# A change to a kernel

A Trainium2 kernel in raw Bass. Each change is traced through the code before it is run; then its result is given, and at the end why.

## The inputs

From the reference program:

~~~python
D_MODEL = 1024
BATCH = 1
SEQ = 256
DEPTH = 2
HEAD_DIM = 64
N_RET = 6
N_NSA = 6
N_KV = 2
HPG = N_NSA // N_KV
N_GM = 4
GM_DIM = 64
RET_W = N_RET * HEAD_DIM
NSA_W = N_NSA * HEAD_DIM
GM_W = N_GM * GM_DIM
MIX_W = RET_W + NSA_W + GM_W
RET_CHUNK = 128
CMP_LEN = 32
CMP_STRIDE = 16
SEL_BLOCK = 64
N_SEL = 16
WINDOW = 512
Q_BLOCK = 128
GM_CHUNK = 128
N_BUCKETS = 32
MAX_DISTANCE = 128
ROPE_THETA = 10000.0
D_FF = -(-8 * D_MODEL // (3 * 256)) * 256
SPLIT_SIZES = (RET_W, RET_W, RET_W, RET_W, NSA_W, 3 * 2 * N_KV * HEAD_DIM, 3 * N_NSA, 2 * GM_W)
IN_W = sum(SPLIT_SIZES)
EPS = 1e-6
BIG = 1e9
NEG = -1e30
DEPTH_2 = 1
D_MIX = D_MODEL
GLA_WIDTH = D_MIX // 2
S5_WIDTH = D_MIX - GLA_WIDTH
GLA_HEADS = 4
GLA_DV = GLA_WIDTH // GLA_HEADS
GLA_DK = GLA_DV // 2
GLA_LOWRANK = 16
GLA_TAU = 16.0
GLA_CHUNK = 64
S5_CH = 16
S5_GROUPS = S5_WIDTH // S5_CH
S5_STATE = 64
DT_MIN = 1e-3
DT_MAX = 1e-1
N_EXPERTS = 32
TOP_K = 4
D_FF_2 = D_MODEL
SWIGLU_ALPHA = 1.702
SWIGLU_LIMIT = 7.0
def setup_inputs(seed=0):
    out = dict(first_inputs(seed))
    for name, value in second_inputs(seed + 1).items():
        if name != "x":
            out[name + "_2"] = value
    return out
def setup_inputs(seed=0):
    import zlib
    import numpy as np
    out = dict(_drawn_inputs(seed))
    spreads = {}
    factors = {'nsa_q_gain': 8.0,
     'nsa_k_gain': 8.0,
     'gm_b': 3.543,
     'mix_post_g_2': 3.163,
     'ffn_post_g_2': 4.708,
     'b_alpha_2': 2.954,
     'gla_norm_g_2': 3.2,
     's5_lambda_re_2': 200.0,
     's5_lambda_im_2': 2.74,
     's5_log_dt_2': 2.872,
     's5_b_re_2': 13.504,
     's5_b_im_2': 10.036,
     's5_c_re_2': 3.508,
     's5_c_im_2': 3.536,
     's5_glu_b_2': 8.0,
     'router_b_2': 4.303,
     'exp_b_gu_2': 8.0,
     'exp_b_down_2': 8.0}
    for name, (base, spread) in spreads.items():
        noise = np.random.default_rng([zlib.crc32(name.encode()), seed]).standard_normal(out[name].shape)
        drawn = base * np.exp(spread * noise) if base else spread * noise
        out[name] = __import__('jax').numpy.asarray(drawn.astype(out[name].dtype))
    for name, factor in factors.items():
        out[name] = (out[name] * factor).astype(out[name].dtype)
    return out
~~~

## The kernel

This version passes the check below. Parts that the changes do not touch are left out, as marked.

~~~python
from contextlib import ExitStack
import numpy as np
import concourse.bass as bass
from concourse import mybir
F32 = mybir.dt.float32
I32 = mybir.dt.int32
U32 = mybir.dt.uint32
ALU = mybir.AluOpType
ACT = mybir.ActivationFunctionType
AX_X = mybir.AxisListType.X
P = 128
T, TT = 256, 2
D, KC = 1024, 8
DEPTH = 2
# ... lines 15 to 17 left out
HD, NH = 64, 6
# ... lines 19 to 32 left out
NCMP = 15
WIN_BUCKETS = 32
PC_ATTN, PC_FFN, PC_QG, PC_KG, PC_GB, PC_PE, PC_WS, PC_W2 = 0, 8, 16, 17, 20, 24, 56, 568
PC_N = 568 + 128
K_ID, K_GAIN, K_FLIP, K_COS, K_SIN, K_DEC, K_TRI = 0, 128, 136, 264, 328, 392, 392 + 6 * 256
# ... lines 38 to 42 left out
K_ALL = K_EM + 128
# ... lines 44 to 50 left out
Q_GG = 802 + 1024
Q_N = Q_GG + 2
ENDS_AT = 64
DT, MAG, ANG, SIN_, COS_, T1, T2, ABR, ABI, FRE, FIM, GLB = (slice(16 * i, 16 * i + 16) for i in range(12))
# ... lines 55 to 103 left out
    def to(self, ins, sem, value):
        ins.then_inc(sem, 1)
        self.eng.wait_ge(sem, value)
# ... lines 107 to 110 left out
        assert self.n == self.steps, ("links in the loop", self.n, self.steps)
        self.base, self.n = self.start + trips * self.steps, 0
def attention_loads():
    return [("win", n) for n in range(5)] + [("cw1", 0)] + [("win", n) for n in range(5, WIN_BLOCKS)] + [("wout", n) for n in range(2)]
# ... lines 115 to 121 stand in the diff
    DOWN_ORDER += [(_j, which) for which in (FIRST, SECOND, SIXTH, FIFTH, FOURTH, THIRD, SEVENTH)]
DOWN_ORDER += [(DN_SLOTS - 2, which) for which in (FIRST, SECOND, SIXTH, FIFTH, THIRD)]
DOWN_ORDER += [(DN_SLOTS - 1, which) for which in (FIRST, SIXTH, SECOND, FIFTH, THIRD)]
DOWN_ORDER += [(_j, which) for which in (SEVENTH, FOURTH) for _j in (DN_SLOTS - 2, DN_SLOTS - 1)]
# ... lines 126 to 128 left out
def first_plan():
    blocks = [("gu", i) for i in range(FF_BLOCKS)] + [("dn", j) for j in range(DN_SLOTS)]
    due = [(max(0.0, k - LAYER_RING + 1.0), key) for k, key in enumerate(blocks) if k >= 2]
    for h in range(HALVES):
        over = next(b for b in range(len(CHUNKS)) if sum(CHUNKS[:b + 1]) >= 4 * (h - 1)) if h >= 2 else -1.0
        due.append((over + 0.7, ("ada", h)))
    return blocks[:2] + [("params", 0)] + [key for _, key in sorted(due, key=lambda one: one[0])]
def last_plan():
    keys = [("gu", 0), ("gu", 1), ("params", 1)] + [("gu", i) for i in range(2, FF_BLOCKS)] + [("dn", j) for j in range(DN_SLOTS)]
# ... lines 138 to 158 left out
PLACE, LOADS_BEFORE = place_loads()
USES_BEFORE = [n + (0, 0, 1, 1, 2, 2)[s] for s, n in enumerate(LOADS_BEFORE)]
SUMS_BEFORE = USES_BEFORE[3] + 2
def counts_before(steps):
    at, out = 0, {}
    for name, n in steps:
        out[name] = at
        at += n
    return out
# ... lines 168 to 171 left out
def slot_done(l, j):
    return max(down_done(l, j, which) for which in DOWN_BANK)
def sums_of(l, j):
# ... lines 175 to 181 stand in the diff
    ("n_hd_1", 4), ("u_ed", 1), ("al_d", 1), ("al_b", 1), ("al_q", 1), ("sc_d", 2), ("st_d", 1), ("go_d", 2), ("s5_d", 1), ("w_x2_0", 2), ("w_x2_1", 2), ("w_h1", 1),
    ("m_ch", 1), ("m_top", 1), ("m_gd", 1), ("m_cnt", 1), ("m_tab", 1), ("r_done", 2)])
def program(nc, a, out, scratch):
    ctx = ExitStack()
    with ctx:
# ... lines 187 to 190 left out
        mega = sb("mega", [P, 4096 * RING + TT * D + TT * IN_W])
        ring = mega[:, 0:4096 * RING].rearrange("p (s n) -> p s n", s=RING)
        x = sb("x", [P, TT, D])
        xn = mega[:, 4096 * RING:4096 * RING + TT * D].rearrange("p (t d) -> p t d", t=TT)
# ... lines 195 to 200 left out
        tenth = sb("tenth", [P, 4096])
        par = sb("par", [P, PC_N])
        bm = sb("bm", [P, NH, T])
        K = sb("K", [P, K_ALL])
        tmp = sb("tmp", [P, 1536])
        st = sb("st", [P, 256])
# ... lines 207 to 217 left out
        S = [ws[:, 2048 + 384 * i:2432 + 384 * i] for i in range(4)]
# ... lines 219 to 228 left out
        ident = K[:, K_ID:K_ID + P]
        bm_rows = bm[:, :, :].rearrange("p h t -> p (h t)")
        pf = proj[:, :, :].rearrange("p t c -> p (t c)")
        blf = late[:, 13 * T:13 * T + 4 * NCMP * 16]
# ... lines 233 to 240 left out
        tsums = ((pf[:, 3072:3584], pf[:, 3584:4096], blf[:, 0:512], pf[:, 5924:6436]),
                 (K[:, K_DEC:K_DEC + 512], K[:, K_DEC + 512:K_DEC + 1024], tmp[:, 512:1024], tmp[:, 1024:1536]))
        tsums = [[m.rearrange("p (k t) -> p k t", k=4) for m in each] for each in tsums]
        wsums = [[area[:, 1024 * i:1024 * i + 1024] for i in range(3)] for area in (pf, ring[:, 4, :])]
# ... lines 245 to 251 stand in the diff
        def quarters(i, l):
            wt = ring[:, PLACE[("gu", i), l][0], :].rearrange("p (k n) -> p k n", k=KC)
            return [[wt[:, 4 * kh:4 * kh + 4, 256 * nh:256 * nh + 256] for nh in range(2)] for kh in range(2)]
        def down_rows(j, l):
            return pf[:, 0:2048] if (j, l) == (DN_SLOTS - 1, 1) else ring[:, PLACE[("dn", j), l][0], 0:min(4096, 1024 * (FF_TILES - 4 * j))]
# ... lines 257 to 259 left out
        def act_tiles(j, l, t, h):
            if j < DN_SLOTS - 1:
                return act_T[l][2 * j + h][:, 256 * t:256 * t + 256]
            return act_T[l][2 * j][:, 256 * t + P * h:256 * t + P * h + P]
        def act_sum(j, i):
            n = 256 if j < DN_SLOTS - 1 else P
# ... lines 266 to 276 left out
        g_row = pf[:, 2048:4096]
        gate_rows = tenth[:, 0:2048]
        p2 = pf[:, 4096:4096 + Q_N]
        g_ffn = K[:, K_DEC:K_DEC + 1024]
        junk = K[:, K_DEC + 1024:K_DEC + 1536]
# ... lines 282 to 288 left out
        la, lb = tTf[:, 2048:2560], tTf[:, 2560:3072]
        alr = tTf[0:16, 3072:3328]
        bmf = bm[:, :, :].rearrange("p h t -> p (h t)")
# ... lines 292 to 304 stand in the diff
        zt = [K[:, K_DEC:K_DEC + 1024].rearrange("p (a n) -> p a n", a=2), xn[:, :, 512:1024]]
        yq = tTf[:, 1024:2048]
        dtile = [t.rearrange("p (a n) -> p a n", a=2) if len(t.shape) == 2 else t for t in (bmf[:, 0:1024], xn[:, :, 0:512], xn[:, :, 0:512], ssm[:, 0:2, :])]
        gst = [K[:, K_DEC + 1024:K_DEC + 1280], K[:, K_DEC + 1280:K_DEC + 1536], tmp[:, 1024:1280]]
        glu_w = post.rearrange("p (k n) -> p k n", k=4)
        bgu = bmf[:, 1024:1536]
        mgs, mth = tmp[:, 512:1024], K[:, K_DEC + 1024:K_DEC + 1536]
# ... lines 312 to 318 left out
        xr = par[:, 0:512]
# ... lines 320 to 343 left out
        freed = [sem(f"freed{i}") for i in range(RING)]
# ... lines 345 to 361 left out
        def _(sp):
            sp.dma_start(x[:, 0, :], a["x"][0, 0:P, :]).then_inc(g.s_id, 16)
            for n, (key, l) in enumerate(LOADS):
                if key[0] == "params":
                    sp.wait_ge(g.s_wo, TT * (l + 1))
                    sp.dma_start(p2, a["params_2"]).then_inc(g.r_par, 16)
                    if l == 0:
                        sp.dma_start(c_in, a["c_row"].broadcast_to([P, D])).then_inc(g.r_row, 16)
                    else:
                        sp.dma_start(ssm.rearrange("p i n -> p (i n)"), a["ssm_matrices"]).then_inc(g.r_ssm, 16)
                        sp.dma_start(post, a["post_gains"].broadcast_to([P, 2048])).then_inc(g.r_row, 16)
# ... lines 373 to 379 left out
                if key[0] == "glu":
                    sp.wait_ge(g.p_v, len(DOWN_ORDER) * DEPTH)
                    sp.dma_start(post, a["s5_glu_w"]).then_inc(g.r_glu, 16)
                    continue
                if (key, l) not in PLACE:
                    sp.wait_ge(g.s_gd, 1)
# ... lines 386 to 388 left out
                sp.wait_ge(freed[slot], use + 1)
                src, width = source_2(key) if key[0] in ("ada", "win2", "wout2") else source(key, l)
                if n == 0:
                    sp.dma_start(ring[:, slot, 0:width // 2], src[:, 0:width // 2]).then_inc(g.r_ssm, 16)
                    sp.dma_start(x[:, 1, :], a["x"][0, P:2 * P, :]).then_inc(g.s_x, 16)
                    sp.dma_start(ring[:, slot, width // 2:width], src[:, width // 2:width]).then_inc(landed[slot], 16)
                    continue
                if n == LAYER_RING - 1:
                    sp.wait_ge(g.s_b0, 1)
                    sp.dma_start(scratch, brow).then_inc(g.s_b1, 16)
                    sp.dma_start(K[:, K_FLIP:K_ALL], a["constants"][:, K_FLIP:K_ALL]).then_inc(g.s_k, 16)
# ... lines 400 to 402 left out
                sp.dma_start(ring[:, slot, 0:width], src).then_inc(landed[slot], 16)
            for s in FIRST_ORDER:
                sp.wait_ge(freed[s], USES_BEFORE[s] + 1)
                sp.dma_start(slot_of(0, s), a["exp_w"][0, s]).then_inc(landed[s], 16)
            sp.wait_ge(landed[3], 16 * LOADS_BEFORE[3] + 16)
            sp.dma_start(slot_of(1, 3), a["exp_w"][1, 3]).then_inc(landed[3], 16)
            sp.wait_ge(g.pe2, PE2["gl_p"] + 1)
            sp.wait_ge(landed[0], 16 * LOADS_BEFORE[0] + 16)
            sp.dma_start(slot_of(1, 0), a["exp_w"][1, 0]).then_inc(landed[0], 16)
            sp.wait_ge(g.dve2, DVE2["s5_d"] + 1)
            sp.wait_ge(landed[2], 16 * LOADS_BEFORE[2] + 16)
# ... lines 414 to 417 left out
            sp.wait_ge(landed[1], 16 * LOADS_BEFORE[1] + 16)
# ... lines 419 to 422 left out
            for e in range(1, N_EXPERTS):
                before, done = done, items_until(e - 1)
                for s in range(4 if e == 1 else 0, RING):
                    last = (s + 2) % RING
                    sp.wait_ge(freed[last], (before if s < 4 else done) + (USES_BEFORE[last] + 1))
                    sp.wait_ge(landed[s], 16 * (e + LOADS_BEFORE[s]))
# ... lines 429 to 434 left out
        def _(act):
            link = Link(act, g.s_act)
            act.dma_start(K[:, 0:K_FLIP], a["constants"][:, 0:K_FLIP]).then_inc(g.s_id, 16)
# ... lines 438 to 441 left out
            def decay_rows(q):
                tile = dtile[q].rearrange("p a (b t) -> p a b t", b=2)
                mag = s5v[:, MAG][:, 4 * q:4 * q + 4].rearrange("p (a b) -> p a b", a=2).unsqueeze(3)
                link(nc.scalar.activation(tile, mag.broadcast_to([P, 2, 2, T]), ACT.Copy))
                link.to(nc.scalar.activation(tile[:, :, :, 0:1], mag, ACT.Copy, scale=0.0), g.u_de, q + 1)
            for l in range(DEPTH):
# ... lines 448 to 459 left out
                for t in range(TT):
                    act.wait_ge(g.s_xt, TT * l + t + 1)
                    turned(g.s_ha, TT * l, t, (K[:, K_GAIN:K_GAIN + 8], par[:, PC_ATTN:PC_ATTN + 8])[l])
                    if l == 0 and t == 0:
                        act.dma_start(par[:], a["layer_params"][0]).then_inc(g.s_par, 16)
# ... lines 465 to 467 left out
                def projected(b):
                    act.wait_ge(g.s_pj, l * 14 + 2 * b + 2)
                    act.sem_inc(freed[PLACE[("win", b), l][0]], 1)
# ... lines 471 to 482 left out
                def exps(p):
                    for i in range(2):
# ... lines 485 to 487 left out
                        link(nc.scalar.activation(s[:, 0:256], s[:, 0:256], ACT.Exp, scale=-1.0, bias=st[:, 64 + 2 * c + 1:64 + 2 * c + 2],
                                                  accum_out=st[:, 96 + 2 * c + 1:96 + 2 * c + 2]))
                        link.to(nc.scalar.activation(s[:, 256:384], s[:, 256:384], ACT.Exp, scale=-1.0, bias=st[:, 64 + 2 * c:64 + 2 * c + 1],
                                                     accum_out=st[:, 96 + 2 * c:96 + 2 * c + 1]), g.s_ex, l * 12 + c + 1)
# ... lines 492 to 554 left out
                if l + 1 < DEPTH:
                    act.dma_start(par[:], a["layer_params"][l + 1]).then_inc(g.s_par, 16)
# ... lines 557 to 564 left out
                def fast_block(i):
# ... lines 566 to 575 left out
                    act.sem_inc(freed[PLACE[("gu", i), l][0]], 1)
                    link.to(nc.scalar.activation(th_T[:, 256:512], gate_1, ACT.Tanh, scale=0.5), g.s_th, l * (2 * FF_BLOCKS - 1) + 2 * i + 1)
                if l == 0:
                    act.wait_ge(g.dve2, DVE2["c_row"] + 1)
                    link.to(nc.scalar.activation(PS[:, 6:8, :], c_row.rearrange("p (b n) -> p b n", b=2), ACT.Copy), g.act2, ACT2["c_ps"] + 1)
                else:
                    act.wait_ge(g.dve2, DVE2["u_ang"] + 1)
                    link(nc.scalar.activation(s5v[:, MAG], s5v[:, MAG], ACT.Exp))
                    link(nc.scalar.activation(s5v[:, SIN_], s5v[:, ANG], ACT.Sin))
                    link.to(nc.scalar.activation(s5v[:, COS_], s5v[:, ANG], ACT.Sin, scale=0.5), g.act2, ACT2["u_sin"] + 1)
# ... lines 586 to 588 left out
                    fast_block(i)
                def freed_down(j):
                    if (("dn", j), l) in PLACE:
                        act.wait_ge(g.p_v, slot_done(l, j))
# ... lines 593 to 601 stand in the diff
                    for j in range(DN_SLOTS - 2, DN_SLOTS):
                        freed_down(j)
            act.wait_ge(g.dve2, DVE2["x_add_0"] + 1)
            link.to(nc.scalar.activation(tTf[:, 0:1024], x[:, 0, :], ACT.Square, accum_out=st[:, 230:231]), g.act2, ACT2["n_sq"] + 1)
            act.wait_ge(g.p_v, down_done(1, DN_SLOTS - 2, SEVENTH))
            act.wait_ge(g.dve2, DVE2["n_y_0"] + 1)
# ... lines 608 to 615 stand in the diff
            act.wait_ge(g.pe2, PE2["n_t"] + 1)
# ... lines 617 to 622 stand in the diff
                    link(shifted(c, 0, 4 + c // 4, 0))
            act.wait_ge(g.pe2, PE2["n_t"] + 2)
            for c in range(4, KC):
                link.to(shifted(c, 1, 7, 0), g.act2, ACT2["n_hc"] + c - 3)
            decay_rows(1)
# ... lines 628 to 636 left out
            copied(alr, PS[0:16, 5, 0:256], g.act2, ACT2["al_e"] + 1)
# ... lines 638 to 714 left out
            act.sem_inc(freed[PLACE[("wout2", 0), 1][0]], 1)
            mixed_squares(1, 1)
            act.sem_inc(freed[PLACE[("wout2", 1), 1][0]], 1)
# ... lines 718 to 736 left out
            with act.Fori(0, items) as n:
# ... lines 738 to 744 left out
                act.sem_inc(freed[5], 1)
                nc.scalar.activation(ysb, PS[:, 2, :], ACT.Copy).then_inc(g.m_ye, 1)
            for t in range(TT):
# ... lines 748 to 751 left out
                nc.scalar.activation(tbf[:, 1024 * t:1024 * t + 1024].rearrange("p (b n) -> p b n", b=2), PS[:, 4 + 2 * t:6 + 2 * t, :], ACT.Square,
                                     accum_out=st[:, 230 + t:231 + t]).then_inc(g.m_fs, 1)
        @block.vector
        def _(v):
# ... lines 756 to 781 left out
            def chunk(n):
# ... lines 783 to 794 left out
                if c == 3:
                    v.sem_inc(freed[slot], 1)
# ... lines 797 to 810 left out
            def conditions():
                v.wait_ge(g.act2, ACT2["c_th"] + 1)
                link.to(v.scalar_tensor_tensor(c_row, c_junk, 1.0, c_in, ALU.add, ALU.mult), g.dve2, DVE2["c_row"] + 1)
            def angles():
                v.wait_ge(g.r_par, 32)
                v.wait_ge(g.act2, ACT2["u_dt"] + 1)
# ... lines 817 to 823 left out
            def cosines():
                v.wait_ge(g.act2, ACT2["u_sin"] + 1)
                link(v.tensor_tensor(s5v[:, COS_], s5v[:, COS_], s5v[:, COS_], ALU.mult))
                link.to(v.tensor_scalar(s5v[:, COS_], s5v[:, COS_], -2.0, 1.0, ALU.mult, ALU.add), g.dve2, DVE2["u_cs"] + 1)
            def state_matrices():
                link(v.tensor_tensor(s5v[:, ABR], s5v[:, MAG], s5v[:, COS_], ALU.mult))
                link(v.tensor_scalar(s5v[:, ABR], s5v[:, ABR], -1.0, None, ALU.add))
                link(v.tensor_tensor(s5v[:, ABI], s5v[:, MAG], s5v[:, SIN_], ALU.mult))
                lre, lim = p2[:, Q_LRE:Q_LRE + 16], p2[:, Q_LIM:Q_LIM + 16]
                link(v.tensor_tensor(s5v[:, T1], lre, lre, ALU.mult))
                link(v.tensor_tensor(s5v[:, T2], lim, lim, ALU.mult))
                link(v.tensor_tensor(s5v[:, T1], s5v[:, T1], s5v[:, T2], ALU.add))
                link(v.reciprocal(s5v[:, T1], s5v[:, T1]))
                link(v.tensor_tensor(s5v[:, FRE], s5v[:, ABR], lre, ALU.mult))
                link(v.tensor_tensor(s5v[:, T2], s5v[:, ABI], lim, ALU.mult))
                link(v.tensor_tensor(s5v[:, FRE], s5v[:, FRE], s5v[:, T2], ALU.add))
                link(v.tensor_tensor(s5v[:, FRE], s5v[:, FRE], s5v[:, T1], ALU.mult))
                link(v.tensor_tensor(s5v[:, FIM], s5v[:, ABI], lre, ALU.mult))
                link(v.tensor_tensor(s5v[:, T2], s5v[:, ABR], lim, ALU.mult))
# ... lines 843 to 868 stand in the diff
            for l in range(DEPTH):
                def turned(done, n, t, gain):
                    link.to(v.tensor_tensor(hT[:, 0:4, P * t:P * t + P], PS[:, 4 + 2 * t, :].rearrange("p (c m) -> p c m", c=4),
                                            gain[:, 0:4].unsqueeze(2).broadcast_to([P, 4, P]), ALU.mult), done, n + t + 1)
# ... lines 873 to 974 left out
                v.sem_inc(freed[PLACE[("cw1", 0), l][0]], 1)
# ... lines 976 to 1063 left out
                for t in range(TT):
                    aux = tmp[:, 0:384].rearrange("p (h d) -> p h d", d=HD)
# ... lines 1066 to 1068 left out
                for t in range(TT):
                    v.wait_ge(g.s_wo, TT * l + t + 1)
                    if t == 1:
                        v.sem_inc(freed[PLACE[("wout", 1), l][0]], 1)
                        v.sem_inc(freed[4], 1)
                        v.sem_inc(freed[5], 1)
# ... lines 1075 to 1133 left out
                def act_sums(j):
                    n = 4 * (DN_SLOTS * l + j)
                    a11, a12, a21, a22 = (act_tiles(j, l, t, h) for t in range(TT) for h in range(2))
                    s1, s2, s3, s4 = (act_sum(j, i) for i in range(4))
# ... lines 1138 to 1145 left out
                def first_block():
# ... lines 1147 to 1158 left out
                    else:
                        v.wait_ge(g.act2, ACT2["c_ps"] + 1)
                    v.wait_ge(g.s_gv, l + 1)
                    v.sem_inc(freed[PLACE[("gu", 0), l][0]], 1)
# ... lines 1163 to 1170 left out
                def fast_block(i):
# ... lines 1172 to 1194 left out
                    v.sem_inc(g.e_x, 1)
                    next_sums(i, (4,))
                    if i == FF_BLOCKS - 1:
# ... lines 1198 to 1205 stand in the diff
                        v.wait_ge(g.p_v, slot_done(l, j - 1))
                    act_sums(j + 1)
                    condition(FF_BLOCKS + j, 0, 1)
                    v.wait_ge(g.p_v, down_done(l, j, FIFTH))
                    down_sums(j + 1, (1, 2))
                    if j + 1 == DN_SLOTS - 1:
                        down_sums(j + 1, (3, 4))
                    condition(FF_BLOCKS + j, 1, 2)
                    if j + 1 < DN_SLOTS - 1:
                        down_sums(j + 1, (3,))
# ... lines 1216 to 1221 stand in the diff
                    def product(which):
                        v.wait_ge(g.p_v, down_done(l, DN_SLOTS - 1, which))
                        return PS[:, DOWN_BANK[which], :]
# ... lines 1225 to 1251 left out
            def first_scaled():
                v.wait_ge(g.act2, ACT2["n_sq"] + 1)
                link.to(scaled(0), g.dve2, DVE2["n_y_0"] + 1)
            summed_up(lambda t, ins: link.to(ins, g.dve2, DVE2[f"x_add_{t}"] + 1), first_scaled)
            v.wait_ge(g.act2, ACT2["n_sq1"] + 1)
            link(scaled(1))
            link.to(v.tensor_scalar(xn[:, 1, :], x[:, 1, :], st[:, 237:238], None, ALU.mult), g.dve2, DVE2["n_xn_1"] + 1)
            v.wait_ge(g.pe2, PE2["n_t"] + 2)
            for c in range(4):
                link.to(shifted(c, 1, 6, 0), g.dve2, DVE2["n_hd_1"] + c + 1)
            def rotated(q):
                er, ei = (etab[q][:, i, :].rearrange("p (a b t) -> p a b t", a=2, b=2) for i in range(2))
# ... lines 1264 to 1270 stand in the diff
                link(v.tensor_tensor(z2[q % 2].rearrange("p i (j t) -> p i j t", j=4),
                                     etab[q][:, 0, :].rearrange("p (j t) -> p j t", j=4).unsqueeze(1).broadcast_to([P, 2, 4, T]),
                                     PS[:, 0:4, :].rearrange("p j (i t) -> p i j t", i=2), ALU.mult))
                link(v.tensor_tensor(t0, ei, bi_, ALU.mult))
                link.to(v.tensor_tensor(t1, ei, br_, ALU.mult), g.u_bd, q + 1)
                link(v.tensor_tensor(zr, zr, t0, ALU.add))
                link(v.tensor_tensor(zi, zi, t1, ALU.subtract))
            def scanned(q):
                v.wait_ge(g.u_de, q + 1)
                n = 1024 if q in (0, 3) else 512
                rows = [bmf[:, 0:1024]] if q == 0 else [tbf[:, 0:1024]] if q == 3 else [xn[:, a, 0:512] for a in range(TT)]
# ... lines 1282 to 1309 left out
            v.wait_ge(g.act2, ACT2["al_l"] + 1)
# ... lines 1311 to 1314 left out
            v.wait_ge(g.act2, ACT2["al_ln"] + 1)
# ... lines 1316 to 1323 left out
            v.wait_ge(g.act2, ACT2["al_x"] + 1)
# ... lines 1325 to 1392 left out
            v.wait_ge(g.s_gd, 1)
# ... lines 1394 to 1471 left out
            with v.Fori(0, items) as n:
# ... lines 1473 to 1482 left out
                v.wait_ge(freed[3], n + SUMS_BEFORE)
# ... lines 1484 to 1507 left out
        def _(pe):
# ... lines 1509 to 1522 left out
            for s in range(LAYER_RING):
                pe.sem_inc(freed[s], 1)
# ... lines 1525 to 1530 left out
            for l in range(DEPTH):
# ... lines 1532 to 1538 left out
                def first_rows():
                    w0 = ring[:, PLACE[("win", 0), 0][0], 0:KC * WIDTH[0]].rearrange("p (k n) -> p k n", k=KC)
                    def part(t, ks):
# ... lines 1542 to 1553 left out
                    part(0, range(4, KC)).then_inc(g.s_pj, 1)
                    pe.wait_ge(g.s_hd, 2)
                    pe.wait_ge(g.s_ha, 2)
                    part(1, range(KC)).then_inc(g.s_pj, 1)
# ... lines 1558 to 1721 left out
                def mixed(t, tiles, nhs=(0, 1)):
                    for nh in nhs:
# ... lines 1724 to 1726 left out
                        if 2 in tiles and t == 1 and nh == 0:
                            ins.then_inc(freed[PLACE[("wout", 0), l][0]], 1)
# ... lines 1729 to 1797 left out
                for t in range(TT):
                    pe.wait_ge(g.s_mre, TT * l + t + 1)
                    mixed(t, (0, 1, 2)).then_inc(g.s_wo, 1)
# ... lines 1801 to 1804 left out
                def first_block():
                    wt = arrived(("gu", 0), l).rearrange("p (k n) -> p k n", k=KC)
                    for part in range(2):
# ... lines 1808 to 1818 left out
                        ins.then_inc((g.s_gu, g.s_gv)[part], 1)
# ... lines 1820 to 1824 left out
                def fast_block(i):
# ... lines 1826 to 1828 left out
                    s1, s2, s4 = sums_like(l, b11)
# ... lines 1830 to 1856 left out
                def down_product(j, which):
# ... lines 1858 to 1864 left out
                    s1, s2, s4 = down_sums_of(l, j)
                    def product(left, right):
# ... lines 1867 to 1869 left out
                        ins.then_inc(g.p_v, 1)
# ... lines 1871 to 1910 left out
            def rows(key, t, bank, ks):
                wt = landed_2(key)
                for k in ks:
                    ins = pe.matmul(PS[:, bank, :], hT[:, k, P * t:P * t + P], wt[:, k, :], start=k == 0, stop=k == KC - 1)
                return ins
# ... lines 1916 to 1920 left out
            def inputs(q):
# ... lines 1922 to 1924 left out
                for j in range(4):
                    part = slice(32 * j, 32 * j + 32)
# ... lines 1927 to 1929 left out
            def outputs(q):
# ... lines 1931 to 1933 left out
                srcs = (pp2[q % 2][:, 0, :], etab[q][:, 1, :], etab[q][:, 0, :], pp2[q % 2][:, 1, :])
# ... lines 1935 to 1939 left out
            def idle_products(n, bank):
                for _ in range(n):
                    pe.matmul(PS[:, bank, :], ident, K[:, K_ONE:K_ONE + 512], start=True, stop=True)
            pe.wait_ge(g.act2, ACT2["n_xa"] + 1)
# ... lines 1944 to 1953 stand in the diff
                pe.wait_ge(g.dve2, DVE2["n_hd_1"] + i + 1)
                pe.matmul(PS[:, 5, 0:256], w0[:, i, 0:P], hT[:, i, :], start=i == 0, stop=False)
# ... lines 1956 to 1962 stand in the diff
            columns(("win2", 0), 1, 6, 0).then_inc(g.u_p, 1)
            columns(("win2", 0), 2, 7, 0).then_inc(g.u_p, 1)
            inputs(1)
            columns(("win2", 0), 3, 6, 0).then_inc(g.u_p, 1)
            pe.wait_ge(g.u_p, 4)
            pe.sem_inc(freed[PLACE[("win2", 0), 1][0]], 1)
            wl = p2[:, Q_WL:Q_WL + 128].rearrange("p (k n) -> p k n", k=KC)
# ... lines 1970 to 1976 stand in the diff
            ins.then_inc(g.pe2, 1)
            rows(("win2", 2), 0, 4, (5, 6, 7)).then_inc(g.vo_p, 1)
            inputs(2)
            pe.wait_ge(g.vo_e, 1)
            for f in range(2):
                ins = columns(("win2", 1), f, 4, 256 * f)
            ins.then_inc(g.qk_p, 1)
            pe.wait_ge(g.dve2, DVE2["al_d"] + 1)
            for f in range(2):
                ins = columns(("win2", 1), 2 + f, 5, 256 * f)
            ins.then_inc(g.qk_p, 1)
            pe.wait_ge(g.qk_e, 1)
            pe.wait_ge(g.dve2, DVE2["u_cm"] + 1)
            outputs(0)
            pe.wait_ge(g.qk_p, 2)
            pe.sem_inc(freed[PLACE[("win2", 1), 1][0]], 1)
            inputs(3)
            rows(("win2", 2), 1, 6, range(KC)).then_inc(g.vo_p, 1)
# ... lines 1995 to 1997 left out
            pe.sem_inc(freed[PLACE[("win2", 2), 1][0]], 1)
            rows(("win2", 3), 0, 7, range(KC)).then_inc(g.vo_p, 1)
            outputs(2)
            pe.wait_ge(g.u_c, 2)
            pe.sem_inc(freed[3], 1)
# ... lines 2003 to 2015 left out
            pe.wait_ge(g.act2, ACT2["ke_e"] + 1)
# ... lines 2017 to 2022 left out
            rows(("win2", 3), 1, 6, range(KC)).then_inc(g.vo_p, 1)
            pe.wait_ge(g.vo_p, 4)
            pe.sem_inc(freed[PLACE[("win2", 3), 1][0]], 1)
# ... lines 2026 to 2033 left out
            for pair in range(2):
                for c in (1, 2, 3):
                    for h in (2 * pair, 2 * pair + 1):
                        half, part = slice(64 * (h % 2), 64 * (h % 2) + 64), slice(64 * (c % 2), 64 * (c % 2) + 64)
# ... lines 2038 to 2052 left out
            for s in (2, 4, 5):
                pe.sem_inc(freed[s], 1)
# ... lines 2055 to 2085 left out
            def logits(t):
                pe.matmul(PS[:, 2 + t, 256:288], lgT[:, t, :], K[:, K_I32:K_I32 + 32], start=True, stop=True).then_inc(g.pe2, 1)
# ... lines 2088 to 2092 left out
            pe.matmul(PS[:, 0, 0:32], ident, p2[:, Q_RB:Q_RB + 32], start=False, stop=True).then_inc(g.pe2, 1)
# ... lines 2094 to 2170 left out
            def item(n, r):
                pe.wait_ge(g.m_xge, n + 1)
                for s in range(3):
# ... lines 2174 to 2177 left out
                    ins.then_inc(freed[s], 1)
# ... lines 2179 to 2182 left out
                sums(r, 3, 1, 1).then_inc(freed[3], 1)
# ... lines 2184 to 2197 left out
                for c in range(KC):
# ... lines 2199 to 2205 left out
                    if c == 3:
                        ins.then_inc(freed[s], 1)
# ... lines 2208 to 2226 left out
        def _(pool):
            link = Link(pool, g.u_pl)
            pool.wait_ge(g.s_k, 16)
            for l in range(DEPTH):
# ... lines 2231 to 2233 left out
                cos, sin = (K[:, o:o + 64].rearrange("p (t f) -> p t f", t=TT).unsqueeze(2).broadcast_to([P, TT, 6, 32]) for o in (K_COS, K_SIN))
                aux = raux.rearrange("p (t h f) -> p t h f", t=TT, h=6)
                for i in range(2):
# ... lines 2237 to 2244 left out
                    link(pool.tensor_tensor(aux, src[:, :, :, 0, :], sin, ALU.mult))
                    link.to(pool.tensor_tensor(dst[:, :, :, 1, :], dst[:, :, :, 1, :], aux, ALU.add), g.s_rope, 2 * l + i + 1)
                if l == 0:
                    pool.wait_ge(g.s_wo, TT)
                    for u in range(1, FF_BLOCKS + 1):
                        key, m = ("gu", u) if u < FF_BLOCKS else ("dn", 0), sums_of(0, u - 1)
                        (b11, b12), (b21, b22) = quarters(u, 0) if u < FF_BLOCKS else down_quarters(0, 0)
                        s1, s2, s4 = sums_like(0, b11)
# ... lines 2253 to 2256 left out
                            pool.wait_ge(g.t_x, m)
                        link.to(pool.tensor_tensor(s1, b12, b11, ALU.subtract), g.t_w, m + 1)
                        link.to(pool.tensor_tensor(s2, b22, s1, ALU.subtract), g.t_w, m + 2)
# ... lines 2260 to 2286 stand in the diff
                    link(pool.tensor_tensor(b1, b0, cw, ALU.mult))
                    link(pool.tensor_tensor(aux, a0, sw, ALU.mult))
                    ins = pool.tensor_tensor(b1, b1, aux, ALU.add)
                    w *= 2
# ... lines 2291 to 2299 stand in the diff
                if i == 0:
# ... lines 2301 to 2310 stand in the diff
            for q in range(4):
                pool.wait_ge(g.u_sc, q + 1)
                if q >= 2:
                    pool.wait_ge(g.u_c, q - 1)
                er, ei, zr = etab[q][:, 0, :], etab[q][:, 1, :], z2[q % 2][:, 0, :]
                link(pool.tensor_tensor(pp2[q % 2][:, 0, :], er, zr, ALU.mult))
                link.to(pool.tensor_tensor(pp2[q % 2][:, 1, :], ei, zr, ALU.mult), g.u_pa, q + 2)
            rw3, rws3 = (m.rearrange("p (k e) -> p k e", k=KC) for m in (rw, rws))
            link(pool.tensor_tensor(rws3, rw3, shift_f.unsqueeze(2).broadcast_to([P, KC, 32]), ALU.mult))
            link.to(pool.tensor_tensor(rw3, rw3, gain_f.unsqueeze(2).broadcast_to([P, KC, 32]), ALU.mult), g.u_pa, 6)
# ... lines 2321 to 2324 left out
            link.to(pool.tensor_copy(g_ffn, g_row[:, 1024:2048]), g.u_pa, 7)
            link.to(pool.tensor_scalar(iota_less, K[:, K_IOTA:K_IOTA + P], -64.0, None, ALU.add), g.u_pa, 8)
            for slot in range(RING):
                pool.wait_ge(landed[slot], LOADS_BEFORE[slot] * 16 + 16)
# ... lines 2329 to 2331 left out
            with pool.Fori(1, items) as n:
                e = pool.value_load(item_i[0:1, bass.ds(n, 1)], min_val=0, max_val=N_EXPERTS - 1)
                for slot in range(RING):
                    pool.wait_ge(landed[slot], (e + LOADS_BEFORE[slot]) * 16 + 16)
# ... lines 2336 to 2356 left out
        rows = slice(64 * half, 64 * half + 64)
# ... lines 2358 to 2405 left out
        tile, rows, half = g // 8, 16 * (g % 8), 64 * (g % 2)
# ... lines 2407 to 2422 left out
~~~

## The check

Each version is built for the chip and then run in the instruction-level simulator with its race detector on. The run must end, and the outputs must be finite and agree with the reference within bounds. A version can fail by a data race, a semaphore race, a deadlock, NaN or inf, wrong values, a read of memory that it has not written, or a refusal by the build. The simulator fills memory that was never written with NaN and refuses most reads of bytes that still belong to an earlier tile.

## Change 1, to the kernel above

~~~diff
--- before.py
+++ after.py
@@ -115,7 +115,7 @@
 RING, LAYER_RING = 6, 4
 FIRST, SIXTH, FIFTH, SEVENTH, THIRD, SECOND, FOURTH = range(1, 8)
 HALVES, MODS = 12, 6
-CHUNKS = (0, 4, 3, 4, 4, 3, 4, 3, 4, 3, 2, 3, 3, 3, 3, 2, 0)
+CHUNKS = (0, 3, 3, 4, 4, 4, 3, 4, 3, 4, 2, 3, 3, 3, 3, 2, 0)
 DN_SLOTS = (FF_BLOCKS + 1) // 2
 DOWN_ORDER = [(0, which) for which in (FIRST, SECOND, FOURTH, SIXTH, FIFTH, THIRD, SEVENTH)]
 for _j in range(1, DN_SLOTS - 2):
@@ -175,7 +175,7 @@
     return 2 * ((FF_BLOCKS - 1 + DN_SLOTS) * l + j)
 PE2 = counts_before([("n_t", 2), ("al_p", 1), ("al_m", 1), ("ke_p", 1), ("sc_p", 1), ("dl_p", 1), ("o_p", 1), ("ot_p", 1), ("gl_p", 1),
     ("w_o", 4), ("w_t0", 1), ("w_lc", 1), ("w_lr0", 1), ("w_t1", 2), ("w_ls0", 1), ("w_lr1", 1), ("w_ls1", 1), ("m_rk", 1), ("m_gp", 1), ("m_bd", 1)])
-ACT2 = counts_before([("c_th", 1), ("c_ps", 1), ("u_dt", 1), ("u_sin", 1), ("n_sq", 1), ("n_xa", 1), ("n_sq1", 1), ("n_ha", 1), ("n_hb", 1), ("n_hc", 4), ("al_e", 1), ("al_l", 1), ("al_ln", 1), ("al_x", 1), ("ke_e", 1),
+ACT2 = counts_before([("c_th", 1), ("c_ps", 1), ("u_dt", 1), ("u_sin", 1), ("n_sq", 1), ("n_xa", 1), ("n_ha", 1), ("n_sq1", 1), ("n_hb", 1), ("n_hc", 4), ("al_e", 1), ("al_l", 1), ("al_ln", 1), ("al_x", 1), ("ke_e", 1),
     ("sg_t", 1), ("o_sq", 2), ("ot_e", 1), ("gl_s", 4), ("w_s1_0", 2), ("w_s2_0", 2), ("w_s1_1", 2), ("w_h0", 1), ("w_lc", 1), ("w_l0", 1), ("w_s2_1", 2), ("w_h1", 1), ("w_l1", 1),
     ("m_exp", 1), ("m_gc", 1)])
 DVE2 = counts_before([("c_row", 1), ("u_ang", 1), ("u_cs", 1), ("u_cm", 1), ("x_add_0", 1), ("n_y_0", 1), ("x_add_1", 1), ("n_xn_1", 1),
@@ -245,7 +245,7 @@
         act_T = [[tbf[:, 512 * i:512 * i + 512] for i in range(4)] + [tenth[:, 2048 + 512 * i:2560 + 512 * i] for i in range(4)] +
                  [tTf[:, 512 * i:512 * i + 512] for i in range(2)] + [tbf[:, 2048:2560]],
                  [tTf[:, 512 * i:512 * i + 512] for i in range(2)] + [ring[:, 4, 3072 + 512 * i:3584 + 512 * i] for i in range(2)] +
-                 [tenth[:, 2048 + 512 * i:2560 + 512 * i] for i in range(4)] + [tenth[:, 512 * i:512 * i + 512] for i in range(2)] + [bm_rows[:, 1024:1536]]]
+                 [tenth[:, 2048 + 512 * i:2560 + 512 * i] for i in range(4)] + [pf[:, 5924:6436], K[:, K_DEC + 1024:K_DEC + 1536]] + [bm_rows[:, 1024:1536]]]
         xnf = mega[:, 4096 * RING:4096 * RING + TT * D]
         e1, e5, e6, p16, p167 = (hTf[:, 256 * i:256 * i + 256] for i in range(5))
         gate_1 = gs_T[1][:, 0:256]
@@ -292,13 +292,13 @@
         eb, ee = bmf[:, 0:512], bmf[:, 512:1024]
         ke = bmf[:, 1024:1536].rearrange("p (t c) -> p t c", t=TT)
         vv2 = tmp[:, 0:1024].rearrange("p (t c) -> p t c", t=TT)
-        s5v, ph = blf[:, 300:492], blf[:, 500:516]
+        s5v, ph = blf[:, 300:492], blf[:, 500:532]
         mc = st[:, 120:152]
         c_in, c_junk, c_row = tmp[:, 512:1536], tenth[:, 0:1024], tenth[:, 1024:2048]
-        paux = par[:, 0:512]
         og, sgate = xn[:, :, 0:512], xn[:, :, 512:1024]
         sct = [half.rearrange("p (c t) -> p c t", c=4) for half in (par[:, 0:512], pf[:, Q_N + 4096:Q_N + 4608])]
         osq = hTf[:, 1024:2048]
+        pair_tab = [ring[:, 3 + 2 * a, :].rearrange("p (b i j t) -> p b i j t", b=2, i=2, j=4) for a in range(2)]
         etab = [ring[:, 3 + 2 * (q // 2), 2048 * (q % 2):2048 * (q % 2) + 2048].rearrange("p (i n) -> p i n", i=2) for q in range(4)]
         z2 = [ring[:, 4, 2048 * i:2048 * i + 2048].rearrange("p (i n) -> p i n", i=2) for i in range(2)]
         pp2 = [ring[:, 2, 2048 * i:2048 * i + 2048].rearrange("p (i n) -> p i n", i=2) for i in range(2)]
@@ -593,9 +593,9 @@
                         act.sem_inc(freed[PLACE[("dn", j), l][0]], 1)
                 for j in range(DN_SLOTS - 2):
                     freed_down(j)
-                    if l == DEPTH - 1 and j == 1:
-                        act.wait_ge(g.dve2, DVE2["u_cm"] + 1)
-                        decay_rows(0)
+                if l == DEPTH - 1:
+                    act.wait_ge(g.dve2, DVE2["u_cm"] + 1)
+                    decay_rows(0)
                 act.wait_ge(g.p_v, down_done(l, DN_SLOTS - 1, FIRST))
                 link.to(nc.scalar.activation(th_T, PS[:, DOWN_BANK[FIRST], :], ACT.Copy), g.s_re, 2 * l + 2)
                 if l == 0:
@@ -608,8 +608,6 @@
             link.to(nc.scalar.activation(xn[:, 0, :], x[:, 0, :], ACT.Copy, scale=st[:, 236:237]), g.act2, ACT2["n_xa"] + 1)
             act.wait_ge(g.p_v, slot_done(1, DN_SLOTS - 2))
             act.sem_inc(freed[PLACE[("dn", DN_SLOTS - 2), 1][0]], 1)
-            act.wait_ge(g.dve2, DVE2["x_add_1"] + 1)
-            link.to(nc.scalar.activation(xn[:, 1, :], x[:, 1, :], ACT.Square, accum_out=st[:, 231:232]), g.act2, ACT2["n_sq1"] + 1)
             def shifted(c, t, bank, col):
                 return nc.scalar.activation(hT[:, c, P * t:P * t + P], PS[:, bank, P * (c % 4):P * (c % 4) + P], ACT.Identity,
                                             bias=mc[:, col + c:col + c + 1], scale=mc[:, col + 8 + c:col + 9 + c])
@@ -617,6 +615,8 @@
             for c in range(KC):
                 if c == 3:
                     link.to(shifted(c, 0, 4, 0), g.act2, ACT2["n_ha"] + 1)
+                    act.wait_ge(g.dve2, DVE2["x_add_1"] + 1)
+                    link.to(nc.scalar.activation(xn[:, 1, :], x[:, 1, :], ACT.Square, accum_out=st[:, 231:232]), g.act2, ACT2["n_sq1"] + 1)
                 elif c == 7:
                     link.to(shifted(c, 0, 5, 0), g.act2, ACT2["n_hb"] + 1)
                 else:
@@ -843,26 +843,27 @@
                 link(v.tensor_tensor(s5v[:, FIM], s5v[:, FIM], s5v[:, T2], ALU.subtract))
                 link(v.tensor_tensor(s5v[:, FIM], s5v[:, FIM], s5v[:, T1], ALU.mult))
                 link(v.tensor_scalar(s5v[:, GLB][:, 0:4], p2[:, Q_GLB:Q_GLB + 4], 0.5, None, ALU.mult))
-            def output_matrices():
+            def output_matrices(part):
                 v.wait_ge(g.r_ssm, 32)
                 cre, cim = (ssm[:, i, :].rearrange("p (j m) -> p j m", j=16) for i in (2, 3))
                 fr, fi = (s5v[:, f].unsqueeze(2).broadcast_to([P, 16, 32]) for f in (FRE, FIM))
                 t1, t2 = (bmf[:, 512 * i:512 * i + 512].rearrange("p (j m) -> p j m", j=16) for i in range(2))
                 t3 = cneg.rearrange("p (j m) -> p j m", j=16)
-                link(v.tensor_tensor(t1, cre, fr, ALU.mult))
-                link(v.tensor_tensor(t2, cim, fi, ALU.mult))
-                link(v.tensor_tensor(t1, t1, t2, ALU.subtract))
-                link(v.tensor_tensor(t3, cre, fi, ALU.mult))
-                link(v.tensor_tensor(t2, cim, fr, ALU.mult))
-                link(v.scalar_tensor_tensor(t3, t3, -1.0, t2, ALU.mult, ALU.subtract))
-                link(v.tensor_copy(cre, t1))
-                link.to(v.tensor_scalar(cim, t1, -1.0, None, ALU.mult), g.dve2, DVE2["u_cm"] + 1)
-                link(v.tensor_scalar(p2[:, Q_GG:Q_GG + 1], p2[:, Q_GG:Q_GG + 1], 0.5, None, ALU.mult))
+                if part == 0:
+                    link(v.tensor_tensor(t1, cre, fr, ALU.mult))
+                    link(v.tensor_tensor(t2, cim, fi, ALU.mult))
+                    link(v.tensor_tensor(t1, t1, t2, ALU.subtract))
+                if part == 1:
+                    link(v.tensor_tensor(t3, cre, fi, ALU.mult))
+                    link(v.tensor_tensor(t2, cim, fr, ALU.mult))
+                    link(v.scalar_tensor_tensor(t3, t3, -1.0, t2, ALU.mult, ALU.subtract))
+                if part == 2:
+                    link(v.tensor_copy(cre, t1))
+                    link.to(v.tensor_scalar(cim, t1, -1.0, None, ALU.mult), g.dve2, DVE2["u_cm"] + 1)
+                    link(v.tensor_scalar(p2[:, Q_GG:Q_GG + 1], p2[:, Q_GG:Q_GG + 1], 0.5, None, ALU.mult))
             def beside(i):
                 if i == 2:
                     state_matrices()
-                if i == 4:
-                    output_matrices()
             link.to(v.memset(st[:, 244:245], 0.0), g.s_tab, 1)
             link.to(v.memset(tmp[:, 0:640], 0.0), g.s_tab, 2)
             v.wait_ge(g.s_id, 32)
@@ -1198,8 +1199,6 @@
                         act_sums(0)
                     v.wait_ge(g.s_th, l * (2 * FF_BLOCKS - 1) + 2 * i + 1)
                     link(v.scalar_tensor_tensor(th_T[:, 256:512], th_T[:, 256:512], 1.0, gate_1, ALU.add, ALU.mult))
-                    if l == DEPTH - 1 and i == 8:
-                        v.wait_ge(g.s_gd, 1)
                     link.to(v.scalar_tensor_tensor(act_T[l][i], th_T, 0.5, us_T, ALU.mult, ALU.mult), g.s_actv, l * FF_BLOCKS + i + 1)
                 def down_slot(j):
                     if j >= 1:
@@ -1216,6 +1215,8 @@
                         v.wait_ge(g.p_v, down_done(l, j, FOURTH))
                         down_sums(j + 1, (4,))
                     condition(FF_BLOCKS + j, 2, 3)
+                    if l == DEPTH - 1 and j < 3:
+                        output_matrices(j)
                 def summed_up(done, between):
                     r1, r2 = th_T, us_T
                     (x00, x01), (x10, x11) = ([x[:, t, 512 * nh:512 * nh + 512] for nh in range(2)] for t in range(TT))
@@ -1264,7 +1265,7 @@
                 zr, zi = (z2[q % 2][:, i, :].rearrange("p (a b t) -> p a b t", a=2, b=2) for i in range(2))
                 t0, t1 = (z.rearrange("p a (b t) -> p a b t", b=2) for z in zt)
                 br_, bi_ = (PS[:, 0:4, 256 * i:256 * i + 256].rearrange("p (a b) t -> p a b t", a=2) for i in range(2))
-                v.wait_ge(g.u_e, q + 1)
+                v.wait_ge(g.u_e, q // 2 + 1)
                 if q == 0:
                     v.wait_ge(freed[4], LOADS_BEFORE[4] + 2)
                 v.wait_ge(g.u_bu, q + 1)
@@ -1944,10 +1945,10 @@
             turn_rows(0, 4, g.pe2)
             idle_products(2, 3)
             pe.wait_ge(g.act2, ACT2["n_ha"] + 1)
-            rows(("win2", 2), 0, 4, (0,))
+            rows(("win2", 2), 0, 4, (0, 1))
             pe.wait_ge(g.dve2, DVE2["n_xn_1"] + 1)
             turn_rows(1, 6, g.pe2)
-            rows(("win2", 2), 0, 4, (1,))
+            rows(("win2", 2), 0, 4, (2,))
             pe.wait_ge(g.act2, ACT2["n_hb"] + 1)
             w0 = landed_2(("win2", 0))
             for i in range(4):
@@ -1956,7 +1957,7 @@
                 pe.wait_ge(g.act2, ACT2["n_hc"] + i + 1)
                 ins = pe.matmul(PS[:, 5, 0:256], w0[:, 4 + i, 0:P], hT[:, 4 + i, :], start=False, stop=i == 3)
             ins.then_inc(g.u_p, 1)
-            rows(("win2", 2), 0, 4, (2,))
+            rows(("win2", 2), 0, 4, (3,))
             pe.wait_ge(g.r_ssm, 32)
             pe.wait_ge(g.dve2, DVE2["u_ed"] + 1)
             inputs(0)
@@ -1970,7 +1971,7 @@
             for k in range(KC):
                 ins = pe.matmul(PS[0:16, 5, 0:256], wl[:, k, :], hT[:, k, :], start=k == 0, stop=k == KC - 1)
             ins.then_inc(g.pe2, 1)
-            rows(("win2", 2), 0, 4, (3, 4))
+            rows(("win2", 2), 0, 4, (4,))
             pe.wait_ge(g.act2, ACT2["al_e"] + 1)
             for p in range(2):
                 ins = pe.matmul(PS[:, 5, 256 * p:256 * p + 256], p2[0:16, Q_WA + P * p:Q_WA + P * p + P], alr, start=True, stop=True)
@@ -2260,27 +2261,26 @@
             pool.wait_ge(g.dve2, DVE2["u_cs"] + 1)
             pool.wait_ge(g.s_hd2, TT * DEPTH)
             pool.wait_ge(g.s_ha2, TT * DEPTH)
-            def table(q):
-                er, ei = (etab[q][:, i, :].rearrange("p (j t) -> p j t", j=4) for i in range(2))
-                cos, sin = (s5v[:, c][:, 4 * q:4 * q + 4].unsqueeze(2) for c in (COS_, SIN_))
-                link(pool.memset(er[:, :, 0:1], 1.0))
-                link(pool.memset(ei[:, :, 0:1], 0.0))
-                link(pool.tensor_copy(er[:, :, 1:2], cos))
-                link(pool.tensor_copy(ei[:, :, 1:2], sin))
+            def tables(a):
+                er, ei = (pair_tab[a][:, :, i] for i in range(2))
+                cos, sin = (s5v[:, c][:, 8 * a:8 * a + 8].rearrange("p (b j) -> p b j", b=2) for c in (COS_, SIN_))
+                link(pool.memset(er[:, :, :, 0], 1.0))
+                link(pool.memset(ei[:, :, :, 0], 0.0))
+                link(pool.tensor_copy(er[:, :, :, 1], cos))
+                link(pool.tensor_copy(ei[:, :, :, 1], sin))
+                pw = ph.rearrange("p (i b j) -> p i b j", i=4, b=2)
                 w = 2
                 while w < T:
-                    c1, s1 = (m[:, :, w - 1:w] for m in (er, ei))
-                    pw = ph.rearrange("p (i j) -> p i j", i=4).unsqueeze(3)
+                    c1, s1 = (m[:, :, :, w - 1] for m in (er, ei))
                     link(pool.tensor_tensor(pw[:, 0], c1, cos, ALU.mult))
                     link(pool.tensor_tensor(pw[:, 1], s1, sin, ALU.mult))
                     link(pool.tensor_tensor(pw[:, 2], c1, sin, ALU.mult))
                     link(pool.tensor_tensor(pw[:, 3], s1, cos, ALU.mult))
                     link(pool.tensor_tensor(pw[:, 0], pw[:, 0], pw[:, 1], ALU.subtract))
                     link(pool.tensor_tensor(pw[:, 2], pw[:, 2], pw[:, 3], ALU.add))
-                    cw = pw[:, 0].broadcast_to([P, 4, w])
-                    sw = pw[:, 2].broadcast_to([P, 4, w])
-                    a0, b0, a1, b1 = er[:, :, 0:w], ei[:, :, 0:w], er[:, :, w:2 * w], ei[:, :, w:2 * w]
-                    aux = paux[:, 0:4 * w].rearrange("p (j t) -> p j t", j=4)
+                    cw, sw = (pw[:, i].unsqueeze(3).broadcast_to([P, 2, 4, w]) for i in (0, 2))
+                    a0, b0, a1, b1 = er[:, :, :, 0:w], ei[:, :, :, 0:w], er[:, :, :, w:2 * w], ei[:, :, :, w:2 * w]
+                    aux = g_row[:, 0:8 * w].rearrange("p (b j t) -> p b j t", b=2, j=4)
                     link(pool.tensor_tensor(a1, a0, cw, ALU.mult))
                     link(pool.tensor_tensor(aux, b0, sw, ALU.mult))
                     link(pool.tensor_tensor(a1, a1, aux, ALU.subtract))
@@ -2291,9 +2291,12 @@
                     if w < T:
                         link(ins)
                     else:
-                        link.to(ins, g.u_e, q + 1)
+                        link.to(ins, g.u_e, a + 1)
             pool.wait_ge(freed[3], LOADS_BEFORE[3] + 1)
-            table(0)
+            pool.wait_ge(g.s_wo, TT * DEPTH)
+            tables(0)
+            pool.wait_ge(freed[5], LOADS_BEFORE[5] + 2)
+            tables(1)
             pool.wait_ge(g.r_row, 64)
             for i in range(2):
                 ins = pool.tensor_tensor(g_row[:, 1024 * i:1024 * i + 1024], gate_rows[:, 1024 * i:1024 * i + 1024], post[:, 1024 * i:1024 * i + 1024], ALU.mult)
@@ -2301,10 +2304,6 @@
                     link(ins)
                 else:
                     link.to(ins, g.s_gd, 1)
-            table(1)
-            pool.wait_ge(freed[5], LOADS_BEFORE[5] + 2)
-            table(2)
-            table(3)
             link(pool.memset(sct[0], 0.0))
             link.to(pool.memset(sct[1], 0.0), g.u_pa, 1)
             pool.wait_ge(freed[2], LOADS_BEFORE[2] + 1)
~~~

### Trace

Step 1. Hunks, in order.
- `CHUNKS`: blocks 1 to 9 redistributed.
- `ACT2`: `n_ha` now counts before `n_sq1`.
- `act_T[1][8]` and `[9]`: from `tenth` 0:1024 to `pf[:, 5924:6436]` and `K[:, K_DEC+1024:K_DEC+1536]`.
- `ph` grows to 32 columns; `paux` goes; `pair_tab` views ring slots 3 and 5.
- ACT: `decay_rows(0)` moves behind all `freed_down` calls; the t=1 Square moves behind `n_ha`.
- DVE: `output_matrices` splits into three parts run in `down_slot(0..2)`; the `s_gd` wait at i == 8 goes; `rotated` waits `q // 2 + 1`.
- PE: the `("win2", 2)` row products are regrouped.
- Pool: `table(q)` x4 becomes `tables(a)` x2, both ahead of `s_gd`; the aux buffer is now `g_row`.

Step 2. `CHUNKS`. Old running sums: 0,4,7,11,15,18,22,25,29,32,34,37,40,43,46,48,48. New: 0,3,6,10,14,18,21,25,28,32,34,37,40,43,46,48,48. The total stays 48 = 12 halves x 4. In `first_plan`, half 2 needs a sum of 4, so its block moves from 1 to 2 and its due time from 1.7 to 2.7. Halves 3 to 11 still reach 8, 12, ..., 40 at blocks 3,4,5,6,7,8,9,11,12. Half 2 now loads after gu5 (due 2) and before gu6 (due 3). Its first chunk, 8, is used in block 3, and chunk 3 of half 0 is consumed in block 2. No cycle shows here; `place_loads` is left out.

Step 3. `ACT2` against issue order. ACT issues `n_sq`, `n_xa`, c = 0..2, `n_ha` at c = 3, then `n_sq1`, then `n_hb` at c = 7. The table has the same order, so each `link.to` waits for its own count. Could the new `x_add_1` wait block? Of these counts DVE needs only `n_sq` before it reaches `x_add_1`, and it waits `n_sq1` afterwards. PE waits `n_ha`, then `n_xn_1`, which follows `n_sq1`. The chain runs forward.

Step 4. PE rows. The k sets are now (0,1), (2), (3), (4), (5,6,7): each k once, start at 0, stop at 7. `n_ha` covers hT chunks 0..3 and also the last ACT read of bank 4; k = 4 follows the `n_hb` wait. Later ACT reads for c = 4..7 at t = 0 are of bank 5. These groups are sound.

Step 5. `tables(a)` shapes. 4096 splits as b=2, i=2, j=4, t=256, matching `etab[2a+b]` at 2048*b + 1024*i. `er[:, :, :, 0]` is [P,2,4] and so is each cos slice. `pw` has 4*2*4 = 32 elements, which is `ph`. For w = 2, aux is 16 columns; for w = 128 it is 1024, within `g_row` (pf 2048:4096). The new `s_wo >= TT * DEPTH` wait puts it after layer 1's attention. `u_e` counts 1 and 2, and `rotated` asks 1,1,2,2. All operands are in SBUF, so Pool may use them.

Step 6. `output_matrices`. t1 must survive from part 0 to part 2; it sits in `bmf` 0:512. The printed later writer, `decay_rows(0)`, waits `u_cm`, posted in part 2. ACT has already passed its `freed_down` calls for j = 0..3. `act_T[1][10]` is columns 1024:1536 and is disjoint.

Step 7. The new home of `act_T[1][8]`. What else owns pf 5924:6436? `Q_GG = 802 + 1024` and `Q_N = Q_GG + 2` give 1828. `p2` is pf 4096:5924, just below. But `sct[1]` is `pf[:, Q_N + 4096:Q_N + 4608]` = pf 5924:6436, the same bytes exactly. Pool writes them with `link.to(pool.memset(sct[1], 0.0), g.u_pa, 1)`.

Step 8. The other accesses: DVE writes `act_T[1][8]` in gu block 8. `act_tiles(4, l, t, 0)` names it for down slot 4, since `DN_SLOTS` is 6. `act_sums(4)` takes its tiles on DVE, and a raw-tile product of the slot, FIRST, reads it on PE. Which wait puts the memset after those? Besides the waits of its own links, Pool's waits after its layer loop and before it are `u_cs`, `s_hd2`, `s_ha2`, `freed[3]`, `s_wo`, `freed[5] >= LOADS_BEFORE[5] + 2` and `r_row >= 64`. There is no `p_v` or `s_actv`. The old i == 8 wait on `s_gd` shows that `freed[3]` and `r_row` could both be met before act 8 was written, so they order nothing here. The `freed[2]` wait comes after the memset.

Step 9. Could `freed[5]` close it? Its last release would have to follow slot 4's read. Among the down blocks, the only printed release of that kind is `act.sem_inc(freed[PLACE[("dn", DN_SLOTS - 2), 1][0]], 1)`, after `slot_done(1, 4)`. Suppose dn4 were in slot 5. `DOWN_ORDER` places slot 4's SEVENTH and FOURTH behind slot 5's FIRST. `down_rows(5, 1)` is pf 0:2048, outside `PLACE`, so SP runs `sp.wait_ge(g.s_gd, 1)` before that load. `s_gd` now comes after `tables(1)`, which awaits `freed[5]`. That would be a cycle and a hang.

Step 10. With any earlier block last in slot 5 (a gu, dn0 to dn3, or an ada half) there is no cycle, but the release promises nothing about slot 4's reads. Even dn3's release only covers products up to `slot_done(1, 3)`, and PE starts slot 4 without Pool hearing of it. Placing win2 there would need PE past dn5 and hang likewise. `PLACE` is left out, yet neither branch gives an ordered memset. If slot 5 is free early, the memset may even precede the act 8 write, leaving activations where `sct[1]` should be zero.

Step 11. `act_T[1][9]` in K_DEC+1024:1536: the old content is the decay table, a layer attention input. Later users are `junk`, `gst` and `mth`, on lines partly left out; nothing printed shows an overlap. The removed i == 8 wait guarded `gate_rows` in `tenth`, which no listed `act_T[1]` entry now covers.

Step 12. Weighing. The table merge, the counters and the PE regrouping hold. The fault is the Pool memset of `sct[1]` on the bytes of `act_T[1][8]`, with no wait tying it to the writes and reads of down slot 4. A hang is the alternative only if slot 5's last load is dn4 or later, which a working author would notice at once. The forecast is a data race on pf 5924:6436.

Verdict before the run: it fails with a data race (chance of passing: 17 in 100).

### Result

The version failed with a data race.

~~~text
RaceCondition: Single-core race (core 0)
WRITE(mega) without proper synchronization with prior op WRITE(mega) which is Pool instruction #233, but this WRITE is only synchronized with Pool instructions through #53.
Prior Instruction I-10250 :  PL Memset wait:S[u_pl]>=196 out=[dt.float32@mega_set+32548:[[33060, 128], [1, 512]]] mode=Const constant=0  update:S[u_pa]++1
Current Instruction I-4638 : DVE TensorScalarPtr wait:S[s_dve]>=524 out=[dt.float32@mega_set+32548:[[33060, 128], [1, 512]]] in=[dt.float32@late_set+1024:[[4288, 128], [1, 512]], 0.5, dt.float32@late_set+2560:[[4288, 128], [1, 512]]] op0=AluOpType.mult reverse0=False op1=AluOpType.mult reverse1=False apply_transpose=False is_tensor_scalar_addr=False is_scalar_tensor_tensor=True is_tensor_tensor_scan=False negate_second_output=False  update:S[s_actv]++1
~~~

## Trying a fix

Steps 7, 8 and 10 found this: `mega` offset 32548 is 4096*6 + 2048 + 5924, Pool #233 zeroes `sct[1]`, and DVE I-4638 writes `act_T[1][8]` afterwards, knowing Pool only through #53. The memset needs a wait for the end of down slot 4's products.

~~~diff
--- before.py
+++ after.py
@@ -2306,4 +2306,5 @@
                     link.to(ins, g.s_gd, 1)
             link(pool.memset(sct[0], 0.0))
+            pool.wait_ge(g.p_v, slot_done(1, DN_SLOTS - 2))
             link.to(pool.memset(sct[1], 0.0), g.u_pa, 1)
             pool.wait_ge(freed[2], LOADS_BEFORE[2] + 1)
~~~

All seven products of slot 4 follow its raw reads and, through their sums, DVE's reads and the write of act 8, so the memset comes last. `s_gd` is posted before the new wait, so SP can still load slot 5's rows, and no printed down product needs `u_pa`. The memset ran before act 8 was written, so the hang of step 9 is likely absent. Left-out users of the K columns or `bmf` could still hide a second race. Chance of passing: 77 in 100.

The patched version passed the check.

The patched version passed, though it was not run on a chip. The run confirms that the memset now has the order it lacked, and that neither the hang of step 9 nor a race on the `K` columns or `bmf` shows. The patch cures the fault. That the products of slot 4 cover every read of `act_T[1][8]` rests on left-out lines of `act_sums` and `down_product`; the passing run supports it. The patch gives up the early zeroing of `sct[1]`, which now awaits slot 4. The wait could also stand before the memset of `sct[0]`, holding that back too.

## Why change 1 failed

Two engines that use the same bytes, where at least one writes them, need a semaphore wait, or a chain of such waits, between the two uses. The Trainium skill's overview page says that engines are ordered only through semaphores. Before the change `act_T[1][8]` lay in `tenth` 0:512, clear of `sct[1]`, behind the `s_gd` wait that guarded `gate_rows`. Without an order, a chip could lose the zeros of `sct[1]` or clear a live activation (not run).

The trace in hindsight. The forecast of the trace was right. Steps 7 and 8 decided it: the same 512 columns, and no `p_v` or `s_actv` before the memset. Step 10 said that the memset "may even precede the act 8 write"; the message shows exactly that order. Steps 9 and 10 rested on the left-out `PLACE`, and the hang they kept as an alternative did not occur: the run got through the memset, which stands behind the `freed[5]` wait. Step 11 left the new home of `act_T[1][9]` partly open because users are left out. The patched version keeps that home and passes, which settles it for the simulator.

To carry over. When a tile moves into a reused area, work out the column range of every other view of that area, and for each other engine's write there, even a memset, find the wait, or chain of waits, that orders it against the tile's write and last read. For each other engine's read there, find the one that orders it against the tile's write.
